# A change to a kernel

A Trainium2 kernel in Tile. Each change is traced through the code before it is run; then its result is given, and at the end why.

## The reference

~~~python
import jax, jax.numpy as jnp
from jax import lax
import numpy as np
D_MODEL = 2048
BATCH = 1
SEQ = 1024
DEPTH = 1
D_MIX = D_MODEL
D_A = D_MIX // 2
CHUNK = 128
A_GROUPS = 8
A_GROUP_W = D_A // A_GROUPS
D_B = D_MIX - D_A
HEAD_DIM = 64
N_Q_HEADS = D_B // HEAD_DIM
N_KV_HEADS = 4
Q_PER_KV = N_Q_HEADS // N_KV_HEADS
D_KV = N_KV_HEADS * HEAD_DIM
WINDOW = 128
BLOCK = WINDOW
ROPE_THETA = 10000.0
NORM_EPS = 1e-5
SPLIT_SIZES = (D_A, D_A, D_A, D_B, D_KV, D_KV, D_B)
D_IN = sum(SPLIT_SIZES)
kernel_name = "hymba_gmlp_swa_sink_adaln"
def rms_norm(x, g):
    xf = x.astype(jnp.float32)
    y = xf * lax.rsqrt(jnp.mean(xf * xf, axis=-1, keepdims=True) + NORM_EPS)
    return (y * g.astype(jnp.float32)).astype(x.dtype)
def layer_norm(x, g, b):
    xf = x.astype(jnp.float32)
    mu = jnp.mean(xf, axis=-1, keepdims=True)
    xc = xf - mu
    var = jnp.mean(xc * xc, axis=-1, keepdims=True)
    y = xc * lax.rsqrt(var + NORM_EPS)
    return (y * g.astype(jnp.float32) + b.astype(jnp.float32)).astype(x.dtype)
def modulate(h, shift, scale):
    return h * (1.0 + scale[:, None, :]) + shift[:, None, :]
def rope_tables(seq, dtype):
    inv_freq = ROPE_THETA ** (-jnp.arange(0, HEAD_DIM, 2, dtype=jnp.float32) / HEAD_DIM)
    ang = jnp.arange(seq, dtype=jnp.float32)[:, None] * inv_freq[None, :]
    return jnp.cos(ang).astype(dtype), jnp.sin(ang).astype(dtype)
def apply_rope(x, cos, sin):
    x1, x2 = jnp.split(x, 2, axis=-1)
    c = cos[None, :, None, :]
    s = sin[None, :, None, :]
    return jnp.concatenate([x1 * c - x2 * s, x2 * c + x1 * s], axis=-1)
def chunked_spatial_gating(u, v, ln_g, ln_b, w_s, b_s):
    bsz, seq, _ = v.shape
    n_chunks = seq // CHUNK
    v = layer_norm(v, ln_g, ln_b)
    vg = v.reshape(bsz, n_chunks, CHUNK, A_GROUPS, A_GROUP_W)
    w = w_s * jnp.tril(jnp.ones((CHUNK, CHUNK), w_s.dtype))[None]
    s = jnp.einsum('gts,bcsgd->bctgd', w, vg) + b_s.T[None, None, :, :, None]
    return u * s.reshape(bsz, seq, D_A)
def sliding_window_sink_attention(q, k, v, sinks):
    bsz, seq = q.shape[0], q.shape[1]
    nb = seq // BLOCK
    qb = q.reshape(bsz, nb, BLOCK, N_KV_HEADS, Q_PER_KV, HEAD_DIM)
    kb = k.reshape(bsz, nb, BLOCK, N_KV_HEADS, HEAD_DIM)
    vb = v.reshape(bsz, nb, BLOCK, N_KV_HEADS, HEAD_DIM)
    pad = ((0, 0), (1, 0), (0, 0), (0, 0), (0, 0))
    k_band = jnp.concatenate([jnp.pad(kb, pad)[:, :-1], kb], axis=2)
    v_band = jnp.concatenate([jnp.pad(vb, pad)[:, :-1], vb], axis=2)
    scale = HEAD_DIM ** -0.5
    scores = jnp.einsum('bnqkgd,bnjkd->bnkgqj', qb, k_band).astype(jnp.float32) * scale
    blk = jnp.arange(nb)[:, None]
    qpos = blk * BLOCK + jnp.arange(BLOCK)[None, :]
    kpos = (blk - 1) * BLOCK + jnp.arange(2 * BLOCK)[None, :]
    rel = qpos[:, :, None] - kpos[:, None, :]
    valid = (rel >= 0) & (rel < WINDOW) & (kpos[:, None, :] >= 0)
    scores = jnp.where(valid[None, :, None, None, :, :], scores, -jnp.inf)
    sink = sinks.astype(jnp.float32).reshape(N_KV_HEADS, Q_PER_KV)[None, None, :, :, None, None]
    m = jnp.maximum(jnp.max(scores, axis=-1, keepdims=True), sink)
    p = jnp.exp(scores - m)
    denom = jnp.sum(p, axis=-1, keepdims=True) + jnp.exp(sink - m)
    probs = (p / denom).astype(v.dtype)
    out = jnp.einsum('bnkgqj,bnjkd->bnqkgd', probs, v_band)
    return out.reshape(bsz, seq, N_Q_HEADS * HEAD_DIM)
def setup_inputs(seed: int = 0) -> dict:
    key = jax.random.key(seed)
    ks = jax.random.split(key, 16)
    f32 = jnp.float32
    ada_std = 0.2 * D_MODEL ** -0.5
    return {
        "x": jax.random.normal(ks[0], (BATCH, SEQ, D_MODEL), f32),
        "c": jax.random.normal(ks[1], (BATCH, D_MODEL), f32),
        "w_ada": jax.random.normal(ks[2], (DEPTH, D_MODEL, 3 * D_MODEL), f32) * ada_std,
        "b_ada": jax.random.normal(ks[3], (DEPTH, 3 * D_MODEL), f32) * 0.02,
        "norm_g": 1.0 + 0.02 * jax.random.normal(ks[4], (DEPTH, D_MODEL), f32),
        "w_in": jax.random.normal(ks[5], (DEPTH, D_MODEL, D_IN), f32) * D_MODEL ** -0.5,
        "ln_v_g": 1.0 + 0.02 * jax.random.normal(ks[6], (DEPTH, D_A), f32),
        "ln_v_b": 0.02 * jax.random.normal(ks[7], (DEPTH, D_A), f32),
        "w_spatial": jax.random.normal(ks[8], (DEPTH, A_GROUPS, CHUNK, CHUNK), f32) * (0.5 * CHUNK ** -0.5),
        "b_spatial": 1.0 + 0.02 * jax.random.normal(ks[9], (DEPTH, A_GROUPS, CHUNK), f32),
        "sinks": 0.5 * jax.random.normal(ks[10], (DEPTH, N_Q_HEADS), f32),
        "w_out": jax.random.normal(ks[11], (DEPTH, D_MIX, D_MODEL), f32) * D_MIX ** -0.5,
        "w_ada_final": jax.random.normal(ks[12], (D_MODEL, 2 * D_MODEL), f32) * ada_std,
        "b_ada_final": jax.random.normal(ks[13], (2 * D_MODEL,), f32) * 0.02,
        "final_norm_g": 1.0 + 0.02 * jax.random.normal(ks[14], (D_MODEL,), f32),
    }
def reference(x, c, w_ada, b_ada, norm_g, w_in, ln_v_g, ln_v_b, w_spatial, b_spatial,
              sinks, w_out, w_ada_final, b_ada_final, final_norm_g):
    bsz, seq, _ = x.shape
    c_act = jax.nn.silu(c)
    cos, sin = rope_tables(seq, x.dtype)
    offs = np.cumsum((0,) + SPLIT_SIZES)[:-1].tolist()[1:]
    for l in range(DEPTH):
        mod = c_act @ w_ada[l] + b_ada[l]
        shift, scale, gate = jnp.split(mod, 3, axis=-1)
        h = modulate(rms_norm(x, norm_g[l]), shift, scale)
        proj = h @ w_in[l]
        u_a, v_a, z_a, q, k, v, z_b = jnp.split(proj, offs, axis=-1)
        y_a = chunked_spatial_gating(u_a, v_a, ln_v_g[l], ln_v_b[l], w_spatial[l], b_spatial[l])
        q = apply_rope(q.reshape(bsz, seq, N_Q_HEADS, HEAD_DIM), cos, sin)
        k = apply_rope(k.reshape(bsz, seq, N_KV_HEADS, HEAD_DIM), cos, sin)
        v = v.reshape(bsz, seq, N_KV_HEADS, HEAD_DIM)
        y_b = sliding_window_sink_attention(q, k, v, sinks[l])
        y = jnp.concatenate([y_a * jax.nn.silu(z_a), y_b * jax.nn.silu(z_b)], axis=-1)
        x = x + gate[:, None, :] * (y @ w_out[l])
    mod_f = c_act @ w_ada_final + b_ada_final
    shift_f, scale_f = jnp.split(mod_f, 2, axis=-1)
    return modulate(rms_norm(x, final_norm_g), shift_f, scale_f)
_first_inputs = setup_inputs
def setup_inputs(seed=0):
    import zlib
    import numpy as np
    out = dict(_first_inputs(seed))
    spreads = {}
    factors = {'b_ada': 5.787,
     'norm_g': 8.0,
     'ln_v_g': 32.299,
     'ln_v_b': 33.233,
     'w_spatial': 2.975,
     'b_spatial': 32.889,
     'sinks': 64.0,
     'final_norm_g': 7.786,
     'b_ada_final': 2.701}
    for name, (base, spread) in spreads.items():
        noise = np.random.default_rng([zlib.crc32(name.encode()), seed]).standard_normal(out[name].shape)
        drawn = base * np.exp(spread * noise) if base else spread * noise
        out[name] = __import__('jax').numpy.asarray(drawn.astype(out[name].dtype))
    for name, factor in factors.items():
        out[name] = (out[name] * factor).astype(out[name].dtype)
    return out
_narrow_inputs = setup_inputs
def setup_inputs(seed=0):
    out = dict(_narrow_inputs(seed))
    wider = {'ln_v_g': 4.56, 'ln_v_b': 4.56, 'b_spatial': 4.57, 'sinks': 12.0, 'final_norm_g': 3.12}
    for name, times in wider.items():
        mean = out[name].mean()
        out[name] = (mean + times * (out[name] - mean)).astype(out[name].dtype)
    return out
_drawn_inputs = setup_inputs
def setup_inputs(seed=0):
    import zlib
    import numpy as np
    out = dict(_drawn_inputs(seed))
    spreads = {}
    factors = {}
    for name, (base, spread) in spreads.items():
        noise = np.random.default_rng([zlib.crc32(name.encode()), seed]).standard_normal(out[name].shape)
        drawn = base * np.exp(spread * noise) if base else spread * noise
        out[name] = __import__('jax').numpy.asarray(drawn.astype(out[name].dtype))
    for name, factor in factors.items():
        out[name] = (out[name] * factor).astype(out[name].dtype)
    return out
~~~

## The kernel

This version passes the check below. Parts that the changes do not touch are left out, as marked.

~~~python
from collections import deque
from contextlib import ExitStack, nullcontext
import numpy as np
import concourse.bass as bass
import concourse.tile as tile
from concourse import mybir
from concourse._compat import with_exitstack
F32 = mybir.dt.float32
F32R = mybir.dt.float32r
AF = mybir.ActivationFunctionType
ALU = mybir.AluOpType
P = 128
D = 2048
S = 1024
HALF = 512
KT = D // P
# ... lines 17 to 20 left out
GROUPS = ["u0", "u1", "kv", "q0", "q1", "va0", "va1", "zb0", "zb1", "za0", "za1"]
GI = {g: i for i, g in enumerate(GROUPS)}
ADA = {"scale": 0, "shift": 1, "gate": 2, "scale_f": 3, "shift_f": 4}
C_G, C_B, C_FG, C_LG, C_LB, NCOL = 0, 16, 96, 112, 120, 128
def R(t):
    return t.bitcast(F32R)
@with_exitstack
def hybrid_layer(ctx: ExitStack, tc: tile.TileContext, A, out):
    nc = tc.nc
    sp, act, dve, pool, pe = nc.sync, nc.scalar, nc.vector, nc.gpsimd, nc.tensor
    sb = ctx.enter_context(tc.tile_pool(name="sb", bufs=1))
    psum = ctx.enter_context(tc.tile_pool(name="psum", bufs=1, space=bass.MemoryType.PSUM))
# ... lines 33 to 36 left out
    def sm(w, tag, bufs=4, p=P):
        i = turn.get(tag, 0)
        turn[tag] = i + 1
        key = (tag, i % bufs)
        if key not in smalls:
            smalls[key] = st([p, w], f"{tag}_s{i}")
        return smalls[key]
    banks8 = {t: [psum.tile([P, 512], F32, tag=f"{t}{i}", name=f"{t}{i}") for i in range(4)] for t in ("mm", "att")}
    def four(tag):
        return banks8[tag]
    sc_bank, pt_bank, pv_bank = banks8["att"][:2], banks8["att"][2], banks8["att"][3]
    cols = st([P, NCOL], "cols")
    cb = st([P, D], "cb")
    ident = st([P, P], "ident")
    mask = [st([P, 256], f"mask{i}") for i in range(2)]
    ones = st([P, P], "ones")
    tril = st([P, P], "tril")
    snk = st([P, 16], "snk")
    nsnk = st([P, 16], "nsnk")
    mhalf = st([P, 4], "mhalf")
    scale_c = st([P, KT], "scale_c")
# ... lines 58 to 66 left out
    w_hi = [st([P, 512], f"wh{i}") for i in range(3)]
    w_lo = [st([P, 512], f"wl{i}") for i in range(3)]
# ... lines 69 to 72 left out
    Y = [st([P, 2, 512], f"y{j}") for j in range(8)]
    F = [st([P, 512], f"t{i}") for i in range(NF)]
    free = deque(F)
    free_r = deque(st([P, 512], f"r{i}") for i in range(NR))
    cs, pring, tt, zz, misc = F[0:2], F[2:5], F[5:9], F[9:13], F[13]
    def al():
        return free.popleft()
    def fr(*ts):
        free.extend(ts)
    def alr():
        return free_r.popleft()
    def frr(*ts):
        free_r.extend(ts)
    rows_d = dram.tile([5, KT, P], F32, name="rows_d")
    raws = list(w_raw)
    nw = [0, 0]
    lo_pool = [False]
    ahead = [False]
    def boost():
        return tc.high_priority() if ahead[0] else nullcontext()
    def chunk(src):
        r = raws[nw[0] % len(raws)]
        nw[0] += 1
# ... lines 96 to 102 stand in the diff
            if keep is not None:
                act.activation(R(keep[:, :256]), r[:, kk, 256:], AF.Copy)
                dve.tensor_tensor(R(keep[:, 256:512]), r[:, kk, 256:], keep[:, :256], op=ALU.subtract)
                act.activation(R(w_hi[i][:, :256]), r[:, kk, :256], AF.Copy)
# ... lines 107 to 113 stand in the diff
    def next_ring():
        i = nr[0]
        nr[0] += 1
        return rings[i % len(rings)]
    def mod_col(kind, kt, dst):
        acc = C_B + 16 * ADA[kind] + kt
        prev = cols[:, acc:acc + 1]
        for hf in range(2):
            t = next_ring()
            sp.dma_start(out=t, in_=A["ada"][ADA[kind], kt][:, hf * 1024:hf * 1024 + 1024])
            o = sm(1, "pc") if hf == 0 else dst
            dve.tensor_tensor_reduce(t, t, cb[:, hf * 1024:hf * 1024 + 1024], scale=1.0, scalar=prev,
                                     op0=ALU.mult, op1=ALU.add, accum_out=o)
            prev = o
            yield
    def x_stat(t):
        for hf in range(2):
            r = next_ring()
            sp.dma_start(out=r, in_=A["xn"][4 + t][:, hf * 1024:hf * 1024 + 1024])
            act.activation(r, r, AF.Square, accum_out=ssx[:, 2 * t + hf:2 * t + hf + 1])
            yield
    def rstd_cols(dst, ss, n):
        dve.tensor_scalar(ss, ss, 1.0 / n, EPS, op0=ALU.mult, op1=ALU.add)
        pool.tensor_tensor(dst, ss, mhalf[:, :dst.shape[1]], op=ALU.pow)
    def spread(cols_, b, dst, dg):
        for t in range(4):
            dve.tensor_scalar(dg[:, t * P:t * P + P], ident, cols_[:, t:t + 1], None, op0=ALU.mult)
        for t in range(4):
            pe.matmul(b[:, t * P:t * P + P], lhsT=ones, rhs=dg[:, t * P:t * P + P], start=True, stop=True)
        act.activation(dst, b, AF.Copy)
    def to_row(i, c):
        pe.transpose(pv_bank[:KT, :P], c, ident)
        t = sm(P, "row", bufs=1, p=KT)
        act.activation(t, pv_bank[:KT, :P], AF.Copy)
        sp.dma_start(out=rows_d[i], in_=t)
    def load_row(i, pc, t):
        src = rows_d[i].rearrange("k p -> (k p)")[pc * 512:pc * 512 + 512]
        sp.dma_start(out=t, in_=src.partition_broadcast(P))
# ... lines 152 to 156 left out
    Hh, Hl = [None] * KT, [None] * KT
    def feature_major(ps, c, W, kt):
        w = slice(c * P, c * P + P)
        mm3(ps, W[0][:, w], W[1][:, w], R(Hh[kt]), R(Hl[kt]), kt == 0, kt == KT - 1)
    def token_major(ps, t, W, kt, w, opens=True, closes=True):
        tk = slice(t * P, t * P + P)
        mm3(ps, R(Hh[kt])[:, tk], R(Hl[kt])[:, tk], W[0][:, w], W[1][:, w], opens and kt == 0, closes and kt == KT - 1)
    def kt_step(g, banks, W, kt):
        if g == "kv":
            for c in range(2):
                feature_major(banks[c], c, W, kt)
            for t in range(4):
                token_major(banks[2 + t // 2][:, (t % 2) * 256:(t % 2) * 256 + 256], t, W, kt, slice(256, 512),
                            t % 2 == 0, t % 2 == 1)
        elif g in ("va0", "va1"):
            for t in range(4):
                token_major(banks[t], t, W, kt, slice(0, 512))
        else:
# ... lines 175 to 180 stand in the diff
        credit[0] += credit[1]
        while credit[0] >= 1 and side:
            credit[0] -= 1
            try:
                next(side[0])
                settle()
            except StopIteration:
                side.pop(0)
    def drain():
        while side:
            credit[0] = 1
            tick()
    def background(n):
        while n > 0 and bg:
            try:
                next(bg[0])
# ... lines 197 to 203 stand in the diff
        def fetch(i):
            if i < len(steps):
                kt, g = steps[i]
                if (g, kt // 2) not in raw:
                    raw[g, kt // 2] = chunk(A["win"][GI[g], kt // 2])
        def split(i):
# ... lines 210 to 216 stand in the diff
            for k in range(i, i + look[0] + 1):
                fetch(k)
            for k in range(i, i + look[1] + 1):
                split(k)
            kt_step(g, banks[g], W.pop(i), kt)
            if g == gs[-1]:
                if after_kt is not None:
                    after_kt(kt)
                tick()
                if bgn and kt % 2:
                    background(bgn[kt // 2 % len(bgn)])
        return banks
    def grab(dst, ps):
        with tc.high_priority():
            act.activation(dst, ps, AF.Copy)
    def rope(X1, X2, ta, tb, cos, sin):
        dve.tensor_tensor(ta, X1, cos, op=ALU.mult)
        pool.tensor_tensor(tb, X2, sin, op=ALU.mult)
        dve.tensor_tensor(ta, ta, tb, op=ALU.subtract)
        dve.tensor_tensor(tb, X1, sin, op=ALU.mult)
        pool.tensor_tensor(X2, X2, cos, op=ALU.mult)
        dve.tensor_tensor(X2, X2, tb, op=ALU.add)
        act.activation(R(X1), ta, AF.Copy)
        dve.tensor_tensor(R(ta), ta, X1, op=ALU.subtract)
        act.activation(R(tb), X2, AF.Copy)
        dve.tensor_tensor(R(X2), X2, tb, op=ALU.subtract)
        return X1, tb, ta, X2
    def k_stack(parts, j):
        h1, h2, l1, l2 = parts
        rs = slice(32 * j, 32 * j + 32)
        for k, (a, b) in ((K1[j], (h1, h2)), (K2[j], (l1, l2))):
            for r, s in enumerate((a, b, a, b)):
                sp.dma_start(out=k[32 * r:32 * r + 32, P:], in_=s[rs])
    def q_stack(parts, pair):
        Q = [alr() for _ in range(2)]
        for i in range(2):
            hh = 2 * pair + i
            for r, s in enumerate(parts):
                sp.dma_start(out=Q[i][32 * r:32 * r + 32], in_=s[32 * hh:32 * hh + 32])
        return Q
    def v_stage(ps):
        for t in range(4):
            src = ps[t // 2][:, (t % 2) * 256:(t % 2) * 256 + 256].rearrange("p (k d) -> p k d", k=4)
            v = V[1 + t]
            act.activation(R(v[:, :, 0:64]), src, AF.Copy)
            dve.tensor_tensor(R(v[:, :, 64:128]), src, v[:, :, 0:64], op=ALU.subtract)
    def scores(h, kv, pair, n, Q):
        i0 = turn.get("sc", 0)
        turn["sc"] = i0 + 1
        h0 = 4 * kv + 2 * pair
        sps, p = sc_bank[i0 % 2], pring[i0 % len(pring)]
        mk = mask[1 if (h == 0 and n == 0) else 0]
        nm, d2, e2, r2 = sm(2, "nm"), sm(2, "d2"), sm(2, "e2"), sm(2, "r2")
        ps = [p[:, 256 * i:256 * i + 256] for i in range(2)]
        for i in range(2):
            o = sps[:, 256 * i:256 * i + 256]
# ... lines 273 to 290 stand in the diff
            for i in range(2):
# ... lines 292 to 299 stand in the diff
        for j in range(2):
            v = R(V[n + j])[:, kv, :]
            pe.matmul(pv[:, :256], lhsT=v, rhs=R(ph)[:, 256 * j:256 * j + 256], start=j == 0, stop=False)
            pe.matmul(pv[:, :256], lhsT=v, rhs=R(pl)[:, 256 * j:256 * j + 256], start=False, stop=j == 1)
# ... lines 304 to 313 stand in the diff
        return tt[2 * (i % 2)], tt[2 * (i % 2) + 1]
    Qs, parts = {}, {}
    def rope_q(kv):
        parts[kv] = rope(*x_pair(kv), *tpair(kv), *cs)
    def stack(kv, pair):
        Qs[kv, pair] = q_stack(parts[kv], pair)
    done = [0]
    def attention(h):
        units = [(kv, pair, n) for kv in range(4) for pair in range(2) for n in range(4)]
        p, pt = {}, {}
        for s_ in range(len(units) + 3):
            if 0 <= s_ - 2 < len(units):
                pt[s_ - 2] = probs_t(p.pop(s_ - 2))
            if 0 <= s_ - 3:
                values(*units[s_ - 3], *pt.pop(s_ - 3))
                done[0] = s_ - 2
            if s_ < len(units):
                kv, pair, n = units[s_]
                p[s_] = scores(h, kv, pair, n, Qs[kv, pair])
                if n == 3:
                    frr(*Qs.pop((kv, pair)))
                    if kv < 3:
                        stack(kv + 1, pair)
                if pair == 0 and n == 2 and kv < 3:
                    rope_q(kv + 1)
            yield
    def prep_spatial():
        wsp, rg = ring[:2]
        sp.dma_start(out=wsp.rearrange("p (g t) -> p g t", g=8), in_=A["wsT"])
        sp.dma_start(out=rg, in_=A["bs"].rearrange("g t -> (g t)").partition_broadcast(P))
        dve.tensor_tensor(wsp.rearrange("p (g t) -> p g t", g=8), wsp.rearrange("p (g t) -> p g t", g=8),
                          tril.unsqueeze(1).broadcast_to((P, 8, P)), op=ALU.mult)
        for q in range(2):
            b = sc_bank[q]
            for i in range(4):
                pe.matmul(b[:, i * P:i * P + P], lhsT=ones, rhs=wsp[:, (4 * q + i) * P:(4 * q + i + 1) * P], start=True, stop=True)
            for i in range(4):
                g = 4 * q + i
                ri = rg[:, g * P:g * P + P]
# ... lines 353 to 358 stand in the diff
        for t in range(4):
            va = [Y[t][:, i, :] for i in range(2)]
# ... lines 361 to 372 stand in the diff
    S_ = cs + pring + tt[:3]
    def spatial(wsp, rg):
        for g in range(8):
            b = banks8["att"][g % 4]
            for t in range(4):
                pe.matmul(b[:, t * P:t * P + P], lhsT=Y[t][:, g // 4, (g % 4) * P:(g % 4) * P + P],
                          rhs=wsp[:, g * P:g * P + P], start=True, stop=True)
            dve.scalar_tensor_tensor(S_[g].rearrange("p (a b) -> p a b", a=4), b.rearrange("p (a b) -> p a b", a=4),
                                     cols[:, C_LG + g:C_LG + g + 1],
                                     rg[:, g * P:g * P + P].unsqueeze(1).broadcast_to((P, 4, P)),
                                     op0=ALU.mult, op1=ALU.add)
            if g % 2:
                yield
    waiting = []
    def z_mul(base):
        for c in range(4):
            y = Y[base + c // 2][:, c % 2, :]
            pool.tensor_tensor(y, y, zz[c], op=ALU.mult)
    def settle():
        while waiting and done[0] >= waiting[0][1]:
            z_mul(waiting.pop(0)[0])
    def silu_gate(ps, base, need=0):
        for c in range(4):
            with tc.high_priority():
                act.activation(zz[c], ps[c], AF.Silu)
        waiting.append((base, need))
        settle()
    def u_gate(ps, base, s):
        for c in range(4):
            grab(Y[base + c // 2][:, c % 2, :], ps[c])
        for c in range(4):
            y = Y[base + c // 2][:, c % 2, :]
            dve.tensor_tensor(y, y, s[c], op=ALU.mult)
    def build_h(kt, x, rb):
        sh = shift_c[:, kt:kt + 1]
        dve.scalar_tensor_tensor(x, x, scale_c[:, kt:kt + 1], rb, op0=ALU.mult, op1=ALU.mult)
        act.activation(R(Hh[kt]), x, AF.Identity, bias=sh)
        dve.scalar_tensor_tensor(R(Hl[kt]), x, sh, Hh[kt], op0=ALU.add, op1=ALU.subtract)
    ORDER = [4, 5, 6, 7, 0, 1, 2, 3]
    def split_y(js):
        for j in js:
            for i in range(2):
                a, b = alr(), alr()
                act.activation(R(a), Y[j][:, i, :], AF.Copy)
                dve.tensor_tensor(R(b), Y[j][:, i, :], a, op=ALU.subtract)
                Hh[2 * j + i], Hl[2 * j + i] = a, b
    def out_evac(ps, t, c0, w, grow, ssq, k, am):
        s = al()
        x = Y[2 * t + c0 // 1024][:, (c0 // 512) % 2, c0 % 512:c0 % 512 + w]
        dve.tensor_tensor(s[:, :w], ps, grow, op=ALU.mult)
        dve.tensor_tensor(x, x, s[:, :w], op=ALU.add)
        act.activation(s[:, :w], x, AF.Square, accum_out=ssq[:, k:k + 1])
        if am is not None:
            dve.tensor_tensor(x, x, am, op=ALU.mult)
        fr(s)
    def y_mm(ps, f, t, Wh, Wl, first, last):
        tk = slice(t * P, t * P + P)
        mm3(ps, R(Hh[f])[:, tk], R(Hl[f])[:, tk], Wh, Wl, first, last)
    def out_phase(h, bgn):
        G = [load_row(0, c, al()) for c in range(4)]
        Am = [load_row(1, c, al()) for c in range(4)] if h else [None] * 4
        Bm = [load_row(2, c, al()) for c in range(4)] if h else [None] * 4
        for j in ORDER:
            t, hf = 4 * h + j // 2, j % 2
            sp.dma_start(out=Y[j], in_=A["xn"][t][:, hf * 1024:hf * 1024 + 1024])
        ssq = sm(20, "ssq", bufs=2)
        for c in range(4):
            if c == 3 and h:
                break
            bk = four("att" if c % 2 == 0 else "mm")
            for pr in range(8):
                raw = chunk(A["wout"][c, pr])
                for kk in range(2):
                    W = split_w(raw, kk)
                    f = 2 * ORDER[pr] + kk
                    for t in range(4):
                        y_mm(bk[t], f, t, W[0], W[1], pr == 0 and kk == 0, pr == 7 and kk == 1)
                    if c == 3:
                        frr(Hh[f], Hl[f])
                background(bgn[pr % len(bgn)])
            for t in range(4):
                out_evac(bk[t], t, 512 * c, 512, G[c], ssq, 5 * t + c, Am[c])
        if h == 0:
            fr(*G)
            for t in range(4):
                dve.memset(ssq[:, 5 * t + 4:5 * t + 5], 0.0)
            return ssq
        hold = [alr() for _ in range(8)] + [k[:, :512] for k in K1 + K2]
        bk = four("mm")
        for pr in range(8):
            raw = chunk(A["wout"][3, pr])
            for kk in range(2):
                W = split_w(raw, kk, hold[2 * pr + kk])
                f = 2 * ORDER[pr] + kk
                for t in range(4):
                    y_mm(bk[t][:, :256], f, t, W[0][:, :256], W[1][:, :256], pr == 0 and kk == 0, pr == 7 and kk == 1)
        for t in range(4):
            out_evac(bk[t][:, :256], t, 1536, 256, G[3][:, :256], ssq, 5 * t + 3, Am[3][:, :256])
        bk = four("att")
        for t in range(4):
            for i in range(KT):
                W = R(hold[i])
                y_mm(bk[t][:, :256], 2 * ORDER[i // 2] + i % 2, t, W[:, :256], W[:, 256:512], i == 0, i == KT - 1)
            out_evac(bk[t][:, :256], t, 1792, 256, G[3][:, 256:], ssq, 5 * t + 4, Am[3][:, 256:])
            finish(h, t, ssq, Bm)
    def finish(h, t, ssq, Bm):
        v, r = sm(1, "fv"), sm(1, "frs")
        dve.reduce_sum(v, ssq[:, 5 * t:5 * t + 5], axis=mybir.AxisListType.X)
        rstd_cols(r, v, D)
        for hf in range(2):
            for i in range(2):
                x = Y[2 * t + hf][:, i, :]
                dve.scalar_tensor_tensor(x, x, r, Bm[2 * hf + i], op0=ALU.mult, op1=ALU.add)
            sp.dma_start(out=out[4 * h + t][:, hf * 1024:hf * 1024 + 1024], in_=Y[2 * t + hf].rearrange("p a b -> p (a b)"))
    for q in range(2):
        w = slice(1024 * q, 1024 * q + 1024)
        sp.dma_start(out=cb[:, w], in_=A["c"][w].partition_broadcast(P))
        act.activation(cb[:, w], cb[:, w], AF.Silu)
    pool.memset(ones, 1.0)
    dve.memset(mhalf, -0.5)
    sp.dma_start(out=cols, in_=A["cols"])
    dve.tensor_scalar(cols[:, C_B:C_B + 16], cols[:, C_B:C_B + 16], 1.0, None, op0=ALU.add)
    dve.tensor_scalar(cols[:, C_B + 48:C_B + 64], cols[:, C_B + 48:C_B + 64], 1.0, None, op0=ALU.add)
    X = [F[i // 2] if i % 2 == 0 else Y[4 + i // 4][:, (i // 2) % 2, :] for i in range(KT)]
    acc, rb, sq = F[8], F[9], F[10:12]
    rings = ring + [y.rearrange("p a b -> p (a b)") for y in Y[1:4]]
    raws = w_raw + Y[:1]
    def g1_kt(kt):
        if kt == 2:
            sp.dma_start(out=ident, in_=A["ident"])
        for _ in mod_col("scale", kt, scale_c[:, kt:kt + 1]):
            pass
        sp.dma_start(out=X[kt], in_=A["xT"][0, kt])
        Hh[kt], Hl[kt] = alr(), alr()
        a = scale_c[:, kt:kt + 1]
        dve.tensor_tensor(a, a, cols[:, C_G + kt:C_G + kt + 1], op=ALU.mult)
        act.activation(R(Hh[kt]), X[kt], AF.Copy, scale=a)
        dve.scalar_tensor_tensor(R(Hl[kt]), X[kt], a, Hh[kt], op0=ALU.mult, op1=ALU.subtract)
        if kt == 0:
            act.activation(acc, X[kt], AF.Square)
        else:
# ... lines 514 to 520 stand in the diff
    def g1_evac(i, t):
        grab(Y[t][:, i, :], vb[("va0", "va1")[i]][t])
    g1_evac(0, 0)
    with tc.high_priority():
        b = banks8["mm"][0]
        for t in range(4):
            pe.matmul(b[:, t:t + 1], lhsT=acc[:, t * P:t * P + P], rhs=ones[:, :1], start=True, stop=True)
        v4 = sm(4, "v4")
        dve.tensor_scalar(v4, b[:, :4], 1.0 / D, EPS, op0=ALU.mult, op1=ALU.add)
        pool.tensor_tensor(rx[0], v4, mhalf, op=ALU.pow)
        spread(rx[0], b, rb, sq[0])
    for i in range(2):
        for t in range(4):
            if i + t:
                g1_evac(i, t)
    def g2_kt(kt):
# ... lines 537 to 543 stand in the diff
    sp.dma_start(out=snk, in_=A["sinks"].partition_broadcast(P))
    dve.tensor_scalar(nsnk, snk, -1.0, None, op0=ALU.mult)
    for j in range(4):
        pool.memset(K1[j][:, :P], 0.0)
        pool.memset(K2[j][:, :P], 0.0)
    pool.memset(V[0], 0.0)
    def gate_bg():
        for kt in range(KT):
            yield from mod_col("gate", kt, gate_c[:, kt:kt + 1])
        to_row(0, gate_c)
        for t in range(4):
            yield from x_stat(t)
    def corr_bg():
        to_row(3, shift_c)
        for pc in range(4):
            load_row(3, pc, misc)
            for c2 in range(4):
                t = next_ring()
                sp.dma_start(out=t, in_=A["wvaT"][pc, c2])
                for i in range(2):
                    c = 2 * c2 + i
                    acc_ = corr[:, c:c + 1] if pc % 2 else corr2[:, c:c + 1]
                    prev = 0.0 if pc == 0 else (corr2 if pc % 2 else corr)[:, c:c + 1]
                    ti = t[:, 512 * i:512 * i + 512]
                    dve.tensor_tensor_reduce(ti, ti, misc, scale=1.0, scalar=prev,
                                             op0=ALU.mult, op1=ALU.add, accum_out=acc_)
                yield
        to_row(4, corr)
    def final_bg():
        for kt in range(KT):
            yield from mod_col("scale_f", kt, scf_c[:, kt:kt + 1])
        dve.tensor_tensor(scf_c, scf_c, cols[:, C_FG:C_FG + 16], op=ALU.mult)
        for kt in range(KT):
            yield from mod_col("shift_f", kt, shf_c[:, kt:kt + 1])
# ... lines 578 to 580 left out
    def half(h, kq):
        ahead[0] = True
        done[0], credit[0], credit[1] = 0, 0.0, 0.0
        for i, n in enumerate(("cos", "sin")):
            sp.dma_start(out=cs[i], in_=A[n][h])
        for i in range(2):
            grab(zz[2 + i], kq["kv"][i])
        def q_grab(ps, kvs):
            for i in range(4):
                grab(x_pair(kvs[i // 2])[i % 2], ps[i])
        q_grab(kq["q0"], (0, 1))
        kparts = rope(zz[2], zz[3], zz[0], zz[1], *cs)
        k_stack(kparts, 0)
        rope_q(0)
        stack(0, 0)
        v_stage(kq["kv"][2:])
        stack(0, 1)
        for j in range(1, 4):
            k_stack(kparts, j)
        lo_pool[0] = h == 0
        side.append(attention(h))
# ... lines 602 to 636 stand in the diff
        split_y((2, 3))
        if h == 0:
            background(1000)
            bg.append(final_bg())
        ssq = out_phase(h, (2,))
        if h == 0:
            background(1000)
            to_row(1, scf_c)
            to_row(2, shf_c)
        return ssq
    ssq = half(0, kq)
    for t in [cb[:, 512 * i:512 * i + 512] for i in range(4)]:
        fr(t)
    v4 = sm(4, "v4")
    sx = ssx.rearrange("p (t two) -> p t two", two=2)
    dve.tensor_tensor(v4, sx[:, :, 0], sx[:, :, 1], op=ALU.add)
    rstd_cols(rx[1], v4, D)
    rb, dg = al(), al()
    with tc.high_priority():
        spread(rx[1], pt_bank, rb, dg)
    fr(dg)
    for kt in range(KT):
        x = al()
        sp.dma_start(out=x, in_=A["xT"][1, kt])
        Hh[kt], Hl[kt] = alr(), alr()
        build_h(kt, x, rb)
        fr(x)
    fr(rb)
    Am = [load_row(1, c, al()) for c in range(4)]
    Bm = [load_row(2, c, al()) for c in range(4)]
    for t in range(4):
        for c in range(4):
            x = Y[2 * t + c // 2][:, c % 2, :]
            dve.tensor_tensor(x, x, Am[c], op=ALU.mult)
        finish(0, t, ssq, Bm)
    fr(*Am, *Bm)
    for j in range(4):
        act.activation(R(K1[j][:, :P]), K1[j][:, 512:], AF.Copy)
        act.activation(R(K2[j][:, :P]), K2[j][:, 512:], AF.Copy)
    V[0], V[4] = V[4], V[0]
    kq = project(["kv"], ["att"])
    kq.update(project(["q0"], ["mm"]))
    half(1, kq)
def kernel(x, c, w_ada, b_ada, norm_g, w_in, ln_v_g, ln_v_b, w_spatial, b_spatial,
# ... lines 681 to 685 left out
    x = np.asarray(x).reshape(S, D)
# ... lines 687 to 692 left out
    parts = [w_ada[:, D:2 * D], w_ada[:, :D], w_ada[:, 2 * D:], w_fin[:, D:], w_fin[:, :D]]
    biases = [b_ada[D:2 * D], b_ada[:D], b_ada[2 * D:], b_fin[D:], b_fin[:D]]
    ada = np.stack([p.T.reshape(KT, P, D) for p in parts])
    cols = np.concatenate([col(np.asarray(norm_g)[0])] + [col(b) for b in biases]
                          + [col(final_norm_g), col(np.asarray(ln_v_g)[0]), col(np.asarray(ln_v_b)[0])], axis=1)
    u, va, za = w_in[:, :1024], w_in[:, 1024:2048], w_in[:, 2048:3072]
    q, k, v, zb = w_in[:, 3072:4096], w_in[:, 4096:4352], w_in[:, 4352:4608], w_in[:, 4608:]
    qp = q.reshape(D, 4, 4, 2, 32).transpose(0, 1, 3, 2, 4).reshape(D, 1024)
    kp = k.reshape(D, 4, 2, 32).transpose(0, 2, 1, 3).reshape(D, 256)
    blocks = {"u0": u[:, :512], "u1": u[:, 512:], "kv": np.concatenate([kp, v], 1), "q0": qp[:, :512], "q1": qp[:, 512:],
              "va0": va[:, :512], "va1": va[:, 512:], "zb0": zb[:, :512], "zb1": zb[:, 512:],
              "za0": za[:, :512], "za1": za[:, 512:]}
# ... lines 705 to 714 left out
    arrays = {
        "xT": x.T.reshape(KT, P, 2, 512).transpose(2, 0, 1, 3),
        "xn": x.reshape(8, P, D),
        "c": np.asarray(c).reshape(D),
# ... lines 719 to 728 left out
        "tril": np.triu(np.ones((P, P), np.float32)),
# ... lines 730 to 732 left out
    A = {n: nc.dram_tensor(n, a.shape, mybir.dt.from_np(a.dtype), kind="ExternalInput").ap() for n, a in arrays.items()}
    out = nc.dram_tensor("out", (8, P, D), F32, kind="ExternalOutput").ap()
    with tile.TileContext(nc) as tc:
        hybrid_layer(tc, A, out)
    r = run_bass_kernel_spmd(nc, [arrays], core_ids=[0])
    return r.results[0]["out"].reshape(1, S, D)
~~~

## The check

Each version is built for the chip and then run in the instruction-level simulator with its race detector on. The run must end, and the outputs must be finite and agree with the reference within bounds. A version can fail by a data race, a semaphore race, a deadlock, NaN or inf, wrong values, a read of memory that it has not written, or a refusal by the build. The simulator fills memory that was never written with NaN and refuses most reads of bytes that still belong to an earlier tile. Tile gives a tile its slot at its first write; tiles of one tag take their slots in the order in which the code first writes them, while other ready work may be reordered; a deadlock over slots is found when the kernel is built. The race detector takes semaphore waits and drains, with what follows from them, as order. Queue order serves between TensorE's matmuls and transposes, except in the row-tile case below; on another engine it does not order a compute instruction's write after an earlier compute instruction's read, whatever the distance. It also counts as data races, when nothing orders them, two engines on one PSUM bank and 32-partition quadrant, reads included; two matmuls from different row tiles of one tiling mode into one bank and quadrant; and two Pool instructions in which different Q7 cores both read or both write the same 16 partitions, the cores being counted from each operand's start partition. A wait on an engine's compute instruction covers its earlier compute instructions. Most reads of SBUF or PSUM bytes last written under another tensor's name are refused, padding included.

## Change 1, to the kernel above

~~~diff
--- before.py
+++ after.py
@@ -96,7 +96,7 @@
         with boost():
             sp.dma_start(out=r, in_=src)
         return r
-    def split_w(r, kk, keep=None):
+    def split_w(r, kk, keep=None, on_pool=False):
         i = nw[1] % 3
         nw[1] += 1
         with boost():
@@ -107,7 +107,7 @@
                 dve.tensor_tensor(R(w_lo[i][:, :256]), r[:, kk, :256], w_hi[i][:, :256], op=ALU.subtract)
                 return R(w_hi[i]), R(w_lo[i])
             act.activation(R(w_hi[i]), r[:, kk, :], AF.Copy)
-            (pool if lo_pool[0] else dve).tensor_tensor(R(w_lo[i]), r[:, kk, :], w_hi[i], op=ALU.subtract)
+            (pool if on_pool else dve).tensor_tensor(R(w_lo[i]), r[:, kk, :], w_hi[i], op=ALU.subtract)
         return R(w_hi[i]), R(w_lo[i])
     nr = [0]
     rings = list(ring)
@@ -175,6 +175,8 @@
             for c in range(4):
                 feature_major(banks[c], c, W, kt)
     bg = deque()
+    def soon():
+        return tc.high_priority(600)
     side = []
     credit = [0.0, 0.0]
     def tick():
@@ -197,7 +199,7 @@
                 n -= 1
             except StopIteration:
                 bg.popleft()
-    def project(gs, tags, per_kt=None, bgn=None, after_kt=None, look=(0, 0)):
+    def project(gs, tags, per_kt=None, bgn=None, after_kt=None, look=(0, 0), pool_lo=()):
         banks = {g: four(t) for g, t in zip(gs, tags)}
         steps = [(kt, g) for kt in range(KT) for g in gs]
         raw, W = {}, {}
@@ -210,7 +212,7 @@
             if i < len(steps) and i not in W:
                 fetch(i)
                 kt, g = steps[i]
-                W[i] = split_w(raw[g, kt // 2], kt % 2)
+                W[i] = split_w(raw[g, kt // 2], kt % 2, on_pool=lo_pool[0] or (g in pool_lo and kt > 1))
         for i, (kt, g) in enumerate(steps):
             if g == gs[0] and per_kt is not None:
                 per_kt(kt)
@@ -273,18 +275,19 @@
             q = R(Q[i])[:, n * P:n * P + P]
             pe.matmul(o, lhsT=q, rhs=R(K1[kv])[:, n * P:n * P + 256], start=True, stop=False)
             pe.matmul(o, lhsT=q, rhs=R(K2[kv])[:, n * P:n * P + 256], start=False, stop=True)
-        for i in range(2):
-            o = sps[:, 256 * i:256 * i + 256]
-            dve.tensor_tensor_reduce(ps[i], o, mk, scale=-0.125, scalar=nsnk[:, h0 + i:h0 + i + 1],
-                                     op0=ALU.add, op1=ALU.min, accum_out=nm[:, i:i + 1])
-        dve.tensor_tensor(e2, snk[:, h0:h0 + 2], nm, op=ALU.add)
-        for i in range(2):
-            act.activation(ps[i], ps[i], AF.Exp, bias=nm[:, i:i + 1], scale=-1.0, accum_out=d2[:, i:i + 1])
-        act.activation(e2, e2, AF.Exp)
-        dve.tensor_tensor(d2, d2, e2, op=ALU.add)
-        dve.reciprocal(r2, d2)
-        act.activation(ps[0], ps[0], AF.Copy, scale=r2[:, 0:1])
-        dve.tensor_tensor(ps[1], ps[1], r2[:, 1:2].broadcast_to((P, 256)), op=ALU.mult)
+        with soon():
+            for i in range(2):
+                o = sps[:, 256 * i:256 * i + 256]
+                dve.tensor_tensor_reduce(ps[i], o, mk, scale=-0.125, scalar=nsnk[:, h0 + i:h0 + i + 1],
+                                         op0=ALU.add, op1=ALU.min, accum_out=nm[:, i:i + 1])
+            dve.tensor_tensor(e2, snk[:, h0:h0 + 2], nm, op=ALU.add)
+            for i in range(2):
+                act.activation(ps[i], ps[i], AF.Exp, bias=nm[:, i:i + 1], scale=-1.0, accum_out=d2[:, i:i + 1])
+            act.activation(e2, e2, AF.Exp)
+            dve.tensor_tensor(d2, d2, e2, op=ALU.add)
+            dve.reciprocal(r2, d2)
+            act.activation(ps[0], ps[0], AF.Copy, scale=r2[:, 0:1])
+            dve.tensor_tensor(ps[1], ps[1], r2[:, 1:2].broadcast_to((P, 256)), op=ALU.mult)
         return p
     def probs_t(p):
         for j in range(2):
@@ -292,8 +295,9 @@
                 c = 256 * j + P * i
                 pe.transpose(pt_bank[:, c:c + P], p[:, 256 * i + P * j:256 * i + P * j + P], ident)
         ph, pl = alr(), alr()
-        act.activation(R(ph), pt_bank, AF.Copy)
-        dve.tensor_tensor(R(pl), pt_bank, ph, op=ALU.subtract)
+        with soon():
+            act.activation(R(ph), pt_bank, AF.Copy)
+            dve.tensor_tensor(R(pl), pt_bank, ph, op=ALU.subtract)
         return ph, pl
     def values(kv, pair, n, ph, pl):
         pv = pv_bank
@@ -304,10 +308,11 @@
         frr(ph, pl)
         y = Y[4 + kv][:, pair, n * P:n * P + P]
         tmp = sm(P, "av", bufs=2)
-        act.activation(tmp[:64], pv[64:, :P], AF.Copy)
-        act.activation(tmp[64:], pv[:64, P:256], AF.Copy)
-        dve.tensor_tensor(y[:64], pv[:64, :P], tmp[:64], op=ALU.add)
-        dve.tensor_tensor(y[64:], pv[64:, P:256], tmp[64:], op=ALU.add)
+        with soon():
+            act.activation(tmp[:64], pv[64:, :P], AF.Copy)
+            act.activation(tmp[64:], pv[:64, P:256], AF.Copy)
+            dve.tensor_tensor(y[:64], pv[:64, :P], tmp[:64], op=ALU.add)
+            dve.tensor_tensor(y[64:], pv[64:, P:256], tmp[64:], op=ALU.add)
     def x_pair(kv):
         return Y[4 + kv][:, 0, :], Y[4 + kv][:, 1, :]
     def tpair(i):
@@ -353,6 +358,7 @@
                 dve.scalar_tensor_tensor(ri, b[:, i * P:i * P + P], cols[:, C_LB + g:C_LB + g + 1], ri, op0=ALU.mult, op1=ALU.add)
         return wsp, rg
     def norm_v(h):
+        assert not waiting
         if h == 0:
             for i in range(2):
                 load_row(4, i, zz[i])
@@ -361,12 +367,14 @@
             if h == 0:
                 for i in range(2):
                     dve.scalar_tensor_tensor(va[i], va[i], rx[0][:, t:t + 1], zz[i], op0=ALU.mult, op1=ALU.add)
+                yield
             stt, mv, rs = sm(12, "bst"), sm(2, "mv"), sm(1, "rs")
             for i in range(2):
                 dve.bn_stats(stt[:, 6 * i:6 * i + 6], va[i])
             dve.bn_aggr(mv, stt.rearrange("p (a b) -> p a b", a=2))
             dve.tensor_scalar(mv[:, 1:2], mv[:, 1:2], EPS, None, op0=ALU.add)
             pool.tensor_tensor(rs, mv[:, 1:2], mhalf[:, :1], op=ALU.pow)
+            yield
             for i in range(2):
                 dve.tensor_scalar(va[i], va[i], mv[:, 0:1], rs, op0=ALU.subtract, op1=ALU.mult)
             yield
@@ -514,7 +522,7 @@
             q = sq[kt % 2]
             act.activation(q, X[kt], AF.Square)
             pool.tensor_tensor(acc, acc, q, op=ALU.add)
-    vb = project(["va0", "va1"], ["mm", "att"], per_kt=g1_kt)
+    vb = project(["va0", "va1"], ["mm", "att"], per_kt=g1_kt, pool_lo=('va0',))
     rings = list(ring)
     raws = list(w_raw)
     nr[0] = nw[0] = 0
@@ -537,7 +545,7 @@
         for _ in mod_col("shift", kt, shift_c[:, kt:kt + 1]):
             pass
         build_h(kt, X[kt], rb)
-    kq = project(["kv", "q0"], ["att", "mm"], per_kt=g2_kt)
+    kq = project(["kv", "q0"], ["att", "mm"], per_kt=g2_kt, pool_lo=('q0',))
     sp.dma_start(out=tril, in_=A["tril"])
     for i in range(2):
         sp.dma_start(out=mask[i], in_=A["mask"][i])
@@ -602,35 +610,35 @@
         def start(kt):
             if kt == 9:
                 credit[0], credit[1] = 0.0, (0.8 if h == 0 else 0.58)
-        q1 = project(["q1"], ["mm"], bgn=(1,), after_kt=start)["q1"]
+        q1 = project(["q1"], ["mm"], bgn=(2,), after_kt=start)["q1"]
         q_grab(q1, (2, 3))
         if h:
             for i, g in enumerate(("va0", "va1")):
                 ps = project([g], ["mm"])[g]
                 for t in range(4):
                     grab(Y[t][:, i, :], ps[t])
-        silu_gate(project(["zb0"], ["mm"], bgn=(1,))["zb0"], 4, 16)
+        silu_gate(project(["zb0"], ["mm"], bgn=(0,))["zb0"], 4, 16)
         ln = norm_v(h)
         def ln_step(kt):
-            if kt >= 6 and kt % 2 == 0:
+            if kt >= 4:
                 next(ln, None)
-        zb1 = project(["zb1"], ["mm"], bgn=(1,), after_kt=ln_step)["zb1"]
+        zb1 = project(["zb1"], ["mm"], bgn=(0,), after_kt=ln_step)["zb1"]
         for _ in ln:
             pass
         silu_gate(zb1, 6, 32)
         rings[:] = ring[2:]
         wr = prep_spatial()
         side.append(spatial(*wr))
-        ps = project(["u0"], ["mm"], bgn=(1,))["u0"]
+        ps = project(["u0"], ["mm"], bgn=(0,))["u0"]
         drain()
         rings[:] = ring
         lo_pool[0] = False
         u_gate(ps, 0, S_[:4])
-        u_gate(project(["u1"], ["mm"], bgn=(1,))["u1"], 2, S_[4:])
-        silu_gate(project(["za0"], ["mm"], bgn=(1,))["za0"], 0)
+        u_gate(project(["u1"], ["mm"], bgn=(2,))["u1"], 2, S_[4:])
+        silu_gate(project(["za0"], ["mm"], bgn=(2,))["za0"], 0)
         def release(kt):
             frr(Hh[kt], Hl[kt])
-        ps = project(["za1"], ["mm"], bgn=(1,), after_kt=release)["za1"]
+        ps = project(["za1"], ["mm"], bgn=(2,), after_kt=release)["za1"]
         split_y((4, 5, 6, 7))
         split_y((0, 1))
         silu_gate(ps, 2)
~~~

### Trace

1. Hunks in diff order.
- `split_w` gains `on_pool`; the low-half subtraction (`w_lo[i]`, SBUF) goes to GpSimd when it is set.
- `soon()` wraps `tc.high_priority(600)`.
- `project` gains `pool_lo`; `on_pool=lo_pool[0] or (g in pool_lo and kt > 1)`.
- `scores`, `probs_t`, `values`: the same instructions in the same order, placed inside `soon()` (`sc_bank`, `pt_bank`, `pv_bank`, `pring`, smalls).
- `norm_v`: `assert not waiting`, plus two extra yields per t.
- va projection gets `pool_lo=('va0',)`; the kv/q0 projection gets `('q0',)`.
- `half`: `bgn` becomes q1 (2,), zb0 (0,), zb1 (0,), u0 (0,), u1/za0/za1 (2,). `ln_step` runs from kt 4 at every kt.

2. Is the GpSimd subtraction legal? Its operands are `R(w_lo[i])`, `r[:, kk, :]` and `w_hi[i]`, all SBUF, all 128 partitions starting at 0. The skill page on PSUM forbids GpSimd only PSUM operands. The same form already runs when `lo_pool[0]` is true. With identical start partitions, core k touches only its own 16 partitions in each instruction. `w_hi[i]` is written by the `act.activation` just above, and Tile tracks that cross-engine dependence. For va0, kt 0 and 1 stay on DVE; kt 2 to 15 go to GpSimd. The three-way rotation of `w_hi`/`w_lo` is unchanged. Closed.

3. Does `soon()` change any data? In `scores`, `ps[i]` still takes score plus mask, scaled by -0.125, then Exp, then the reciprocal scale. Only priority moves, and dependencies come from the traced accesses. The tiles are persistent, in pools with `bufs=1`, and `sm` returns cached tiles, so no slot is newly requested. Whether `high_priority` takes a number is not printed anywhere; existing calls pass none. That stays a small open risk.

4. Can `assert not waiting` fire? `norm_v` is a generator, so the assert runs at the first `next(ln, None)`, now zb1 kt 4. For h=0, `start` sets credit 0.8 at q1 kt 9, giving 7 ticks in q1 and 16 in zb0. 23 × 0.8 = 18.4, so 18 attention steps have run, the last with s_=17 and `done[0]`=15. `silu_gate(..., 4, 16)` therefore leaves (4,16) waiting. At zb1 kt 0 the total is 24 × 0.8 = 19.2: step s_=18 sets done to 16, and `settle` runs `z_mul(4)`. By kt 4 the list is empty. For h=1, 7+48 = 55 ticks × 0.58 = 31.9, so 31 steps and done = 28, and the list is emptied at once. The assert holds, and `zz[0:2]` may be overwritten afterwards.

5. Do the extra yields leave normalisation unfinished? After the projection `for _ in ln: pass` exhausts it, before `prep_spatial` and before the next `silu_gate` writes to `zz`. `stt`, `mv`, `rs` come from rotation 4 of `sm` and are used within one t. Closed.

6. Who writes what `norm_v` reads for h=0? Its first action is `load_row(4, i, zz[i])`, which reads `rows_d[4]`. The only printed writer is `to_row(4, corr)`, the last line of `corr_bg`, which runs only as background work. How many background units come before the read?
- `corr_bg` yields at the level of the `c2` loop: pc 0..3 times c2 0..3 = 16 yields. `to_row(4, corr)` runs only on the 17th `next`, the one that raises StopIteration.
- Before the change: q1 gave 8 units (kt 1,3,...,15), zb0 8, and zb1 kt 1,3,5 gave 3 before the read at kt 6. That is 19. With corr first, the 17th unit ran `to_row(4)`. It works with two to spare.
- After: q1 gives 8 × 2 = 16. zb0 gives `background(0)`, where `while n > 0` fails immediately. zb1 also gives 0. The total is 16.

7. Exact end of the 16 units. At q1 kt 1 units 1 and 2 are pc 0, c2 0 and 1. At kt 7 the second unit is pc 1, c2 3. At kt 15 units 15 and 16 are pc 3, c2 2 and 3; `n` reaches 0 with the generator suspended at its last `yield`. The `except StopIteration` arm is not reached, so `corr` is complete but its row is not stored.

8. Could another printed call push it once more? Between q1 kt 15 and zb1 kt 4 stand `q_grab`, the zb0 projection, `silu_gate` and the creation of `norm_v`. `tick` advances only `side`, which holds attention. The next positive background call is in u1, after `norm_v` and `spatial`. None closes the gap.

9. Could the order of `bg` differ? If `gate_bg` stood first, it would need 32+8 = 40 yields before corr, and the passing version's 19 would not suffice. So corr is first there. Lines 578 to 580, which presumably fill `bg`, are left out; a call there that already advances `corr_bg` would rescue the count. Nothing printed shows one.

10. Consequence. When the load is traced, `rows_d[4]` has no earlier write, so Tile has nothing to order it after; the later `to_row(4)` is only a write after that read. The DMA reads never-written DRAM (NaN fill) for `zz[0]` and `zz[1]`, which `scalar_tensor_tensor` would add to `va`. `rows_d` as a tile has row 3 written; the bytes of row 4 are still unwritten.

11. Remaining places. The gate work (40 units) falls in u1, za0 and za1 (48 units) and `background(1000)` before `out_phase`, so row 0 is stored in time. `drain()` before `u_gate` finishes attention and spatial. `rings` is back to `ring` before background work resumes. For h=1 `norm_v` skips row 4.

12. Weighing: the unwritten row 4 read is met on every schedule, from trace order alone. NaN follows from it, but the read comes first. The doubt left is in lines 578 to 580. The forecast is a read of memory never written.

Verdict before the run: it reads memory that it has not written, or goes out of bounds (chance of passing: 21 in 100).

### Result

The version produced NaN or inf.

~~~text
NonfiniteError: rows_d_178 has 65536 nan elements, 100%
~~~

## Trying a fix

Steps 6 and 7 found this fault. The name `rows_d_178` is the tile `rows_d`, and 65536 is 128 partitions times the 512 floats of one `load_row(4, i, zz[i])`; all are NaN. The row must be stored inside the sixteenth unit, which keeps every changed `bgn`.

~~~diff
--- before.py
+++ after.py
@@ -576,6 +576,7 @@
                     dve.tensor_tensor_reduce(ti, ti, misc, scale=1.0, scalar=prev,
                                              op0=ALU.mult, op1=ALU.add, accum_out=acc_)
+                if pc == 3 and c2 == 3:
+                    to_row(4, corr)
                 yield
-        to_row(4, corr)
     def final_bg():
         for kt in range(KT):
~~~

The sixteenth unit, at q1 kt 15, now traces `to_row(4, corr)` after the last write of `corr`, so Tile orders the loads in `norm_v` behind the store. The count is met with none to spare, and likely rests on `corr_bg` standing first in `bg`. The 40 gate units still fit the 48 of u1, za0 and za1. The transpose shares `pv_bank` between whole attention steps, as before. A race hidden behind the NaN is the main remaining risk. Chance of passing: 88 in 100.

The patched version passed the check.

The run confirms that storing row 4 inside the sixteenth unit is early enough; it was not run on a chip. The patch cures the fault and gives up nothing of the change. "The row must be stored inside the sixteenth unit" is too strong: a seventeenth unit before `norm_v` starts would also serve. That `corr_bg` stands first in `bg` was inferred over left-out lines. No race showed, and no other place needs mending.

## Why change 1 failed

The rule is that traced order must place the write before the read: Tile can order a load only behind a store already traced. Before the change, 8 + 8 + 3 = 19 units ran ahead of the first `next(ln, None)` at kt 6, two more than the 17 needed, and only that count protected the row. A chip would be harmed too, since the load would fetch whatever DRAM held and add it to `va`.

The trace in hindsight. The trace had the right cause but not the right class: the run reports NaN, while the trace forecast a read of memory never written. Steps 6 and 7 decided it, and their counts hold.

Step 12 is false in "NaN follows from it, but the read comes first": the message names NaN in `rows_d` itself, so the read is reported as NaN. Step 1 is false for h=1 in "two extra yields per t": the first added `yield` stands inside `if h == 0:`, so the second half gains one per t; the fault does not turn on it.

Steps 9 and 12 left a doubt over left-out lines 578 to 580. The failing run settles that nothing there advanced `corr_bg` enough, and the patched version, which has no unit to spare, bears out that `corr_bg` receives all 16 units. The build went through, which settles step 3's doubt about `high_priority(600)`. The counts of step 4 hold.

To carry over. When a change alters how many background steps run before a consumer, count the `next` calls up to and including the one that traces the write which the consumer needs (for a write after the last `yield`, one more than the yields), and those of any generator queued ahead. Compare that with what is supplied before the consumer's first read.
